# A change to a kernel

A Trainium2 kernel in raw Bass. Each change is traced through the code before it is run; then its result is given, and at the end why.

## The inputs

From the reference program:

~~~python
D_MODEL = 1024
BATCH = 1
SEQ = 256
DEPTH = 1
RET_HEADS = 4
RET_QK_DIM = 128
RET_V_DIM = 256
RET_CHUNK = 128
RET_QK_W = RET_HEADS * RET_QK_DIM
RET_V_W = RET_HEADS * RET_V_DIM
NA_HEADS = 8
NA_HEAD_DIM = 64
NA_W = NA_HEADS * NA_HEAD_DIM
GRID_W = 64
NA_WIN_ROWS = 8
NA_WIN_COLS = 16
NA_Q_BLOCK_COLS = 16
NA_K_BLOCK_COLS = 32
NA_REL_ROWS = 2 * NA_WIN_ROWS - 1
NA_REL_COLS = 2 * NA_WIN_COLS - 1
D_FF = 2816
RMS_EPS = 1e-6
ROPE_BASE = 10000.0
NEG_INF = -1e30
MIX_SPLITS = (RET_QK_W, RET_QK_W, RET_V_W, RET_V_W, NA_W, NA_W, NA_W, D_MODEL, D_MODEL)
MIX_IN_W = sum(MIX_SPLITS)
DEPTH_2 = 2
N_MIXERS = 2
N_MOBA_LAYERS = (DEPTH_2 + 1) // 2
N_DIFF_LAYERS = DEPTH_2 // 2
MOBA_HEAD_DIM = 64
MOBA_HEADS = D_MODEL // MOBA_HEAD_DIM
MOBA_BLOCK = 256
MOBA_TOPK = 3
MOBA_Q_CHUNK = 16
DIFF_HEAD_DIM = 64
DIFF_HEADS = D_MODEL // (2 * DIFF_HEAD_DIM)
DIFF_Q_BLOCK = 128
D_FF_2 = 4 * D_MODEL
ROPE_THETA = 500000.0
MOBA_ROT = MOBA_HEAD_DIM // 4
LN_EPS = 1e-5
def setup_inputs(seed=0):
    out = dict(first_inputs(seed))
    for name, value in second_inputs(seed + 1).items():
        if name != "x":
            out[name + "_2"] = value
    return out
def setup_inputs(seed=0):
    import zlib
    import numpy as np
    out = dict(_drawn_inputs(seed))
    spreads = {}
    factors = {'na_rel_bias': 8.0,
     'ffn2_post_norm': 3.357,
     'diff_lam_q1_2': 5.783,
     'diff_lam_k1_2': 4.168,
     'diff_lam_k2_2': 3.695,
     'diff_subln_g_2': 8.0}
    for name, (base, spread) in spreads.items():
        noise = np.random.default_rng([zlib.crc32(name.encode()), seed]).standard_normal(out[name].shape)
        drawn = base * np.exp(spread * noise) if base else spread * noise
        out[name] = __import__('jax').numpy.asarray(drawn.astype(out[name].dtype))
    for name, factor in factors.items():
        out[name] = (out[name] * factor).astype(out[name].dtype)
    return out
~~~

## The kernel

This version passes the check below. Parts that the changes do not touch are left out, as marked.

~~~python
from contextlib import ExitStack
import math
import numpy as np
import concourse.bass as bass
from concourse import mybir
ALU = mybir.AluOpType
ACT = mybir.ActivationFunctionType
AX = mybir.AxisListType
F32 = mybir.dt.float32
F32R = mybir.dt.float32r
U32 = mybir.dt.uint32
I32 = mybir.dt.int32
P = 128
SEQ = 256
NT = SEQ // P
D = 1024
KD = D // P
BANK = 512
# ... lines 19 to 128 left out
def two_blocks_kernel(nc, d, out):
    with ExitStack() as ctx:
        def sb(name, shape, dt=F32):
            return ctx.enter_context(nc.sbuf_tensor(name, shape, dt))
        def sem(name):
            return ctx.enter_context(nc.semaphore(name))
        def at(name, shape, offset):
            return nc.alloc_sbuf_tensor_at(name, shape, F32R, offset=offset)
        w_base = (nc.sbuf_base + 31) // 32 * 32
        w_raw = sb("w_raw", [P, RING, UNIT])
        lo_w = at("lo_w", [P, RING, UNIT], w_base)
        hi_w = sb("hi_w", [P, RING, UNIT], F32R)
        x = sb("x", [P, NT, D])
        xT_both = sb("xT", [P, KD, 2, SEQ], F32R)
        xT_hi, xT_lo = xT_both[:, :, 0, :], xT_both[:, :, 1, :]
        hT_hi = sb("hT_hi", [P, 4, SEQ], F32R)
        hT_lo = sb("hT_lo", [P, 4, SEQ], F32R)
        aux = sb("aux", [P, 4096])
        piece_acc = sb("piece_acc", [P, 2, BANK])
        piece_sums = sb("piece_sums", [P, 16 * N_PIECE])
        area_base = (nc.sbuf_base + 31) // 32 * 32
        area = sb("area", [P, 13824])
        hT2_hi = at("hT2_hi", [P, 4, SEQ], area_base + 4 * 8192)
        hT2_lo = at("hT2_lo", [P, 4, SEQ], area_base + 4 * 9216)
        ident = sb("ident", [P, P])
        quad = sb("quad", [P, P])
        table_in = sb("table_in", [P, 8])
        ln_eps = sb("ln_eps", [P, 1])
        root = sb("root", [P, NT])
        half_var = sb("half_var", [P, NT])
        vec_cols = sb("vec_cols", [P, 96])
        adab_cols = sb("adab_cols", [P, 96])
        mod_cols = sb("mod_cols", [P, 96])
        c_act = sb("c_act", [P, KD])
        aff_a = sb("aff_a", [P, 4, KD])
        aff_b = sb("aff_b", [P, 4, KD])
        decay = sb("decay", [P, 2 * RET_H])
        dk = sb("dk", [P, 6, 2 * RET_H])
        lam = sb("lam", [P, 4])
        subln = sb("subln", [P, P])
        na_mask = sb("na_mask", [P, GRID])
        sq = sb("sq", [P, NT, 2])
        rstd = sb("rstd", [P, NT])
        sq_x = sb("sq_x", [P, NT])
        rstd_x = sb("rstd_x", [P, NT])
        newton = sb("newton", [P, 4, 4 * NT])
        moments = sb("moments", [P, NT, 2])
        head_sq = sb("head_sq", [P, 4, NT])
        head_rstd = sb("head_rstd", [P, 4 * NT])
        head_eps = sb("head_eps", [P, 4, NT])
        head_root = sb("head_root", [P, 2, 2 * NT])
        shift = sb("shift", [P, NT])
        top = sb("top", [P, 2, 2, NT])
        total = sb("total", [P, 4, 4])
        inv = sb("inv", [P, 4])
        bst = sb("bst", [P, NT, 2, 6])
        last = sb("last", [P, 8])
        rel_dram = nc.dram_tensor("rel_scratch", (REL_USED * NA_H, GRID * P), F32, kind="Internal").ap()
        head_dram = nc.dram_tensor("head_scratch", (10, 32, 32, P), F32, kind="Internal").ap()
        na_dram = nc.dram_tensor("na_scratch", (NA_SENT, 16, 32, P), F32, kind="Internal").ap()
        p_dram = nc.dram_tensor("weights_scratch", (P_SENT, 24, 32, P), F32, kind="Internal").ap()
        mod_dram = nc.dram_tensor("mod_scratch", (96, P), F32, kind="Internal").ap()
        ps = ctx.enter_context(nc.psum_tensor("ps", [P, 8 * BANK], F32))
        def bank(b, n=1):
            return ps[:, b * BANK:(b + n) * BANK]
        def part(off, n, t=None):
            v = area[:, off:off + n]
            return v if t is None else v.rearrange("p (t n) -> p t n", t=t)
        act_s = part(0, NT * MLP_B, NT)
        hid = part(1024, NT * MLP_B, NT)
        zt = part(2048, NT * D, NT)
# ... lines 200 to 206 stand in the diff
        nv = part(6144, 1024, NT)
        y_nat = part(7168, 2048, NT)
        silu_rg = [part(0, 1024, NT), part(1024, 1024, NT)]
        stage = [part(7168, 1024, NT), part(8192, 1024, NT)]
        bias = [part(10240, 512, NT), part(10752, 512, NT)]
        scr = [part(11264 + 512 * i, 512) for i in range(5)]
        ret_probs, decays = scr[0:2], scr[2:4]
        decay_tmp = scr[4]
        na_scores, na_probs = scr[0], scr[1:3]
        na_probsT = [part(2048 + 512 * h, 512) for h in range(4)] + scr[3:5] + [part(9216 + 512 * h, 512) for h in range(2)]
        na_turned_P = [aux[:, 3072 + 512 * i:3584 + 512 * i] for i in range(2)]
        late_queries, late_turned = [part(0, 1024), part(1024, 1024)], [part(8192, 1024), part(3072, 1024)]
        q2T = [v.rearrange("p (t c n) -> p c t n", c=4, t=NT) for v in late_queries]
        moba_k2T = [part(2048, 1024, 4), part(3072, 1024, 4)]
        diff_k2T = [aux[:, 3072:4096].rearrange("p (c n) -> p c n", c=4), moba_k2T[1]]
        v2 = part(4096, 2048, NT)
        stage2 = [part(6144, 1024, NT), part(7168, 1024, NT)]
        o2 = part(8192, 2048, NT)
        probs = [part(10240, 768), part(11008, 768)]
        moba_probsT = part(11776, 768)
        moba_sent = [part(9216, 768), aux[:, 3072:3840], part(8192, 768), part(9216, 768)]
        probs_w, diff_probsT = part(11776, 384), part(12160, 384)
        rope2_t = [part(12544 + 128 * i, 128, NT) for i in range(4)]
        causal = part(13056, 3 * P)
        rot2 = part(13440, 4 * 8 * ROT).rearrange("p (c t n) -> p c t n", c=2, t=NT)
        vec_rows, later_rows, adab_rows = area[0:32, 0:P], area[0:64, 4608:4608 + P], area[0:96, 4608 + P:4608 + 2 * P]
        rel = area[0:REL_USED * NA_H, 11264 - P:11264]
        mod_rows = piece_acc[0:96, 0, 0:P]
        row_a, row_g, row_b = (aux[:, i * D:(i + 1) * D] for i in range(3))
        ffn_hT = [(hT_hi, hT_lo, 0), (hT_hi, hT_lo, 2), (hT2_hi, hT2_lo, 0)]
        mlp_hT = [(hT_hi, hT_lo, 0), (hT2_hi, hT2_lo, 0)]
        turned_hT = [(hT_hi, hT_lo, 0), (hT_hi, hT_lo, 2), (hT2_hi, hT2_lo, 0), (hT2_hi, hT2_lo, 2)]
        turned_lo, turned_sum, turned_sq = part(0, 512, 2), part(512, 512, 2), part(1024, 512, 2)
        relu_t = [aux[:, 1024 + 512 * i:1536 + 512 * i] for i in range(2)]
        rot1 = aux[:, 2048:2304].rearrange("p (c t n) -> p c t n", c=2, t=NT)
        rope1_t = [aux[:, 2304 + 256 * i:2560 + 256 * i] for i in range(4)]
        row_ffn = part(12288, D)
        lam_in, lam_prod = part(4096, 4 * HD, 4), part(4096 + 4 * HD, HD)
        ada_mlp = part(4096, 2 * UNIT)
        squares_of = aux[:, 3584:4096].rearrange("p (t n) -> p t n", t=NT)
        quarter_f32 = [aux[:, 3072:3584], aux[:, 3584:4096]]
        sq_dump = part(0, 4 * BANK, 4)
        head_squares = piece_acc[:, 1, :].rearrange("p (t n) -> p t n", t=NT)
        w_landed = [sem(f"w_landed{i}") for i in range(RING)]
        w_hi, w_lo, w_used = sem("w_hi"), sem("w_lo"), sem("w_used")
        act_done, hid_done = sem("act_done"), sem("hid_done")
        hidT, hidT_hi, hidT_lo = sem("hidT"), sem("hidT_hi"), sem("hidT_lo")
        up_low, up_sum, up_sq = sem("up_low"), sem("up_sum"), sem("up_squared")
        turned_hi_done, turned_lo_done = sem("turned_hi"), sem("turned_lo")
        part_done = sem("part_done")
        sq_done = sem("sq_done")
        shift_done = sem("shift_done")
        x_quarter, z_quarter = sem("x_quarter"), sem("z_quarter")
        xT_done, xT_out, xT_lo_done = sem("xT_done"), sem("xT_out"), sem("xT_lo_done")
        var_done, root_done = sem("var_done"), sem("root_done")
        xT_pair, xT_lo_pair = sem("xT_pair"), sem("xT_lo_pair")
        z_half, xT_half = sem("z_half"), sem("xT_half")
        third_part_taken = sem("third_part_taken")
        xT_hi_pair, xT_hi_done = sem("xT_hi_pair"), sem("xT_hi_done")
        norm_in, norm_root = sem("norm_in"), sem("norm_root")
        chunksT = sem("chunksT")
        ch_act, ch_lo = sem("ch_act"), sem("ch_lo")
        x_new = sem("x_new")
        xsq_done, rstd_x_done = sem("xsq_done"), sem("rstd_x_done")
        proj_out = sem("proj_out")
        rot_done, headT, headT_out = sem("rot_done"), sem("headT"), sem("headT_out")
        head_turned, head_saved, head_landed = sem("head_turned"), sem("head_saved"), sem("head_landed")
# ... lines 274 to 499 left out
        def _(pe):
# ... lines 501 to 835 left out
            def ret_scores(h):
                pe.wait_ge(head_landed, 2 * 16)
# ... lines 838 to 856 left out
            def na_scores_of(pair):
                pe.wait_ge(head_landed, 4 * 16)
# ... lines 859 to 1080 left out
        def _(act):
# ... lines 1082 to 1270 left out
                        split_hi(u0 + 11 + 2 * j)
                low_part(N_TURN - 1)
                split_hi(u0 + 31)
                turned_hi(N_TURN - 1)
                split_hi(u0 + 32)
                if u0 == U_MLP1:
                    split_hi(u0 + 33)
                    split_hi(u0 + 34)
            act.dma_start(ident[:, :], d["ident"]).then_inc(ld_ident, 16)
            act.dma_start(vec_rows[0:KD, :], d["ffn1_pre_norm"].rearrange("o (k p) -> (o k) p", p=P)).then_inc(ld_gain, 16)
            act.wait_ge(table_zero, 2)
            act.activation(table_in[:, 1:2], table_in[:, 0:1], ACT.Copy)
            f1 = vec_cols[:, C_F1:C_F1 + KD]
            act.wait_ge(vec_out, 1)
            act.wait_ge(xT_done, 1)
            for c in (2, 3):
                src = ps[:, first_chunk(c):first_chunk(c) + P]
                act.activation(xT_hi[:, c, tile(0)], src, ACT.Copy, scale=f1[:, c:c + 1]).then_inc(first_x_hi, 1)
            act.wait_ge(first_landed, 32)
            for k in range(2):
                cols = slice(k * BANK, (k + 1) * BANK)
                act.activation(hi_w[:, 0, cols], w_raw[:, 0, cols], ACT.Copy).then_inc(first_hi, 1)
            act.wait_ge(w_landed[0], 32)
            for k, done in ((2, first_hi), (3, w_hi)):
                cols = slice(k * BANK, (k + 1) * BANK)
                act.activation(hi_w[:, 0, cols], w_raw[:, 0, cols], ACT.Copy).then_inc(done, 1)
            quarter_out(0, 0, 1, f1)
            quarter_out(0, 1, 1, f1)
            act.wait_ge(w_landed[ring_slot(1)], landed(1))
            for k in range(2):
                cols = slice(k * BANK, (k + 1) * BANK)
                act.activation(hi_w[:, 1, cols], w_raw[:, 1, cols], ACT.Copy).then_inc(first_hi, 1)
            act.activation(hi_w[:, 1, UNIT // 2:UNIT], w_raw[:, 1, UNIT // 2:UNIT], ACT.Copy).then_inc(w_hi, 1)
            split_hi(2)
            for t in range(NT):
                x_squares(-1, t)
            for u in range(3, AHEAD):
                split_hi(u)
            act.wait_ge(vec_out, 2)
            act.activation(c_act[:, :], vec_cols[:, C_C:C_C + KD], ACT.Silu).then_inc(c_done, 1)
            swiglu(U_FFN1, B_FFN1, 1, small_vectors)
            after_rms(S_FFN1, U_MIX, vec_cols[:, C_MIX:C_MIX + KD])
            def mix_out(b):
                name, j = MIX_BLOCKS[b]
                act.wait_ge(w_used, U_MIX + 2 * b + 2)
                if b == 0:
                    act.wait_ge(rstd_x_done, 2)
                if b in (2, 3):
                    act.wait_ge(head_turned, b - 1)
                if name == "rg" and j == 0:
                    act.wait_ge(ret_s, RET_H)
                if name == "gr":
                    act.wait_ge(gated, 2)
                if name == "gn":
                    act.wait_ge(ret_y, RET_H)
                    act.wait_ge(at_o, 4)
                func = {"rg": ACT.Silu, "gr": ACT.Sigmoid, "gn": ACT.Sigmoid}.get(name, ACT.Copy)
                col = slice(j * BANK, (j + 1) * BANK)
                for t in range(NT):
                    dst = {"rq": stage[0][:, t, :], "rk": stage[1][:, t, :], "nq": stage[0][:, t, :],
                           "nk": stage[1][:, t, :], "rv": v_nat[:, t, col], "nv": nv[:, t, :],
                           "rg": silu_rg[j][:, t, :], "gr": g_ret[:, t, col], "gn": g_na[:, t, col]}[name]
                    ins = act.activation(dst, bank(4 + 2 * (b % 2) + t), func, scale=rstd_x[:, t:t + 1])
                ins.then_inc(proj_out, 1)
            u = U_MIX
            for slot in range(2 * N_MIX):
                if slot % 2 == 0 and slot >= 2:
                    mix_out(slot // 2 - 1)
# ... lines 1339 to 1345 stand in the diff
                    act.wait_ge(ret_y, h + 1)
                    act.wait_ge(ret_sq, h)
                    if h >= 2:
                        act.wait_ge(ret_out, h - 1)
                    for t in range(NT):
                        off = (2 + h % 2) * BANK + t * RET_DV
                        ins = act.activation(squares_of[:, t, :], ps[:, off:off + RET_DV], ACT.Square,
                                             accum_out=head_sq[:, h % 2, t:t + 1])
                    ins.then_inc(ret_sq, 1)
                if slot in (5, 6, 10, 11):
                    h = (5, 6, 10, 11).index(slot)
                    act.wait_ge(exponent_done, h + 1)
                    act.activation(decays[h % 2], decays[h % 2], ACT.Exp).then_inc(decay_done, 1)
                if 0 <= slot - 15 < NA_H:
                    h = slot - 15
                    act.wait_ge(at_m, h + 1)
                    if h >= 2:
                        act.wait_ge(na_turned, h - 1)
                    for t in range(NT):
                        ins = act.activation(na_probs[h % 2][:, t * SEQ:(t + 1) * SEQ], na_scores[:, t * SEQ:(t + 1) * SEQ],
                                             ACT.Exp, scale=-1.0, bias=top[:, 0, 0, t:t + 1],
                                             accum_out=total[:, h % 2, t:t + 1])
                    ins.then_inc(at_e, 1)
                for pair in {21: (0,), 23: (1,), 25: (2, 3)}.get(slot, ()):
                    off = NA_BANK[pair] * BANK
                    act.wait_ge(at_o, 2 * pair + 2)
                    act.activation(hT_hi[:, pair, :], ps[:, off:off + SEQ], ACT.Copy).then_inc(ch_act, 1)
# ... lines 1373 to 1382 stand in the diff
                split_hi(u + slot + AHEAD)
            chunk_his(CH_MERGED, 4, lambda k: 6 * BANK + k * SEQ, hT_hi, 0)
            for slot in range(2 * N_MIX + 5, 2 * N_MIX + 7):
                split_hi(u + slot + AHEAD)
            chunk_his(CH_MERGED + 4, 4, lambda k: k * SEQ, xT_hi, 4)
            split_hi(U_FFN2 + 1)
            after_rms(S_MIX, U_FFN2, vec_cols[:, C_F2:C_F2 + KD])
            swiglu(U_FFN2, B_FFN2, 3)
            after_rms(S_FFN2, U_MOBA, aff_a[:, 0, :], aff_b[:, 0, :])
            def attention(u0, pb, hb, ab, ch_o, diff):
                tb = ab - P_SENT - NA_SENT
                k2T = diff_k2T if diff else moba_k2T
                def project_out(b):
                    name, j = QKV_BLOCKS[b]
                    n = 2 * j + (name == "k")
                    act.wait_ge(w_used, u0 + 2 * b + 2)
                    if n == 2 and name == "q":
                        act.wait_ge(head_turned, 6 + hb // 2 + 1)
                    if n == 3 and name == "k":
                        act.wait_ge(headT, hb // 2 + 1)
                    for t in range(NT):
                        dst = v2[:, t, j * BANK:(j + 1) * BANK] if name == "v" else stage2[n % 2][:, t, :]
                        ins = act.activation(dst, bank(4 + 2 * (b % 2) + t), ACT.Copy)
                    ins.then_inc(proj_out, 1)
                def weights_out(c):
                    act.wait_ge(at_t, tb + c + 1)
                    if not diff and c == P_SENT:
                        act.wait_ge(p_saved, 64 * P_SENT)
                    act.wait_ge(at_o, ab + c)
                    n = 3 * P if diff else 6 * P
                    dst = diff_probsT if diff else moba_probsT
                    act.activation(dst[:, 0:n], ps[:, 2 * BANK:2 * BANK + n], ACT.Copy).then_inc(at_p, 1)
                def exps(c):
                    act.wait_ge(at_m, ab + c + 1)
                    if diff and c >= 4:
                        act.wait_ge(at_w, c - 3)
                    elif not diff and c >= 4:
                        act.wait_ge(at_shares, c - 3)
                    for e in range(2):
                        for t, cols in enumerate([slice(0, P), slice(P, 3 * P)]):
                            pr = probs[c % 2][:, e * 3 * P:(e + 1) * 3 * P][:, cols]
                            ins = act.activation(pr, pr, ACT.Exp, scale=-1.0, bias=top[:, c % 2, e, t:t + 1],
                                                 accum_out=total[:, c % 4, 2 * e + t:2 * e + t + 1])
                    ins.then_inc(at_e, 1)
                def squares(c):
                    act.wait_ge(at_o, ab + c + 1)
                    act.wait_ge(at_sq, c)
                    act.wait_ge(at_out, c)
                    for t in range(NT):
                        off = 3 * BANK + SEQ + t * P
                        ins = act.activation(head_squares[:, t, 0:P], ps[:, off:off + P], ACT.Square,
                                             accum_out=head_sq[:, c % 4, t:t + 1])
                    ins.then_inc(at_sq, 1)
                def modulation_rows(n):
                    act.wait_ge(mod_T, n + 1)
                    rows, off = (32, 3 * BANK + SEQ) if n else (64, 3 * BANK)
                    act.activation(mod_rows[0:rows, :], ps[0:rows, off:off + P], ACT.Copy).then_inc(mod_row, 1)
                def norm_root_of(n):
                    act.wait_ge(norm_in, n + 1)
                    act.activation(head_root[:, n, :], head_sq[:, 2 * n:2 * n + 2, :].rearrange("p c t -> p (c t)"),
                                   ACT.Sqrt, scale=1.0 / P).then_inc(norm_root, 1)
                def pair_his(n):
                    base = PAIR_BANK[n] * BANK
                    chunk_his(ch_o + 2 * n, 2, lambda k: base + k * SEQ, xT_hi, 2 * n)
                def output_hi(c):
                    act.wait_ge(at_o, ab + c + 1)
                    act.activation((hT_hi if c < 4 else xT_hi)[:, c, :], ps[:, 3 * BANK + SEQ:4 * BANK], ACT.Copy)\
# ... lines 1450 to 1545 left out
        def _(vec):
# ... lines 1547 to 1830 left out
            def swiglu(u0, b0, first, p0, n_pieces, between=None, sums=None):
# ... lines 1832 to 1847 left out
                for i in range(N_FF - 2):
# ... lines 1849 to 1851 left out
                    if piece is not None and i > 0:
                        piece_half(piece, 0, aux)
                    hidden_lo(b, i, 2, ffn_hT[i % 3])
                    if piece is not None and i == 0:
                        piece_half(piece, 0, aux)
                    if piece is not None:
                        piece_half(piece, 1, aux)
# ... lines 1859 to 2040 left out
            for slot in range(2 * N_MIX):
# ... lines 2042 to 2064 left out
                       .then_inc(na_shares, 1)
                    if h < NA_SENT:
                        vec.wait_ge(na_shares, h + 1)
                        if h >= 2:
                            vec.wait_ge(na_saved, 64 * (h - 1))
                        vec.transpose(na_turned_P[h % 2].rearrange("p (m t k) -> p m t k", m=NT, t=NT),
                                      na_probs[h % 2].rearrange("p (t m k) -> p m t k", m=NT, t=NT))\
                           .then_inc(na_turned, 1)
                if slot == 4:
                    later_vectors()
                if slot in (2, 4):
                    n = slot // 2 - 1
                    vec.wait_ge(proj_out, PB_MIX + n + 1)
                    if n == 1:
                        vec.wait_ge(rot_done, 1)
                    for t in range(NT):
                        rows = stage[n][:, t, :].rearrange("p (h c n) -> p h c n", h=RET_H, c=2)
                        a, b = rows[:, :, 0, :], rows[:, :, 1, :]
                        cos, sin = (rot1[:, i, t, :].unsqueeze(1).broadcast_to([P, RET_H, 64]) for i in range(2))
                        tm = [rope1_t[i].rearrange("p (h n) -> p h n", h=RET_H) for i in range(4)]
                        vec.tensor_tensor(tm[0], a, cos, ALU.mult)
                        vec.tensor_tensor(tm[1], b, sin, ALU.mult)
                        vec.tensor_tensor(tm[2], a, sin, ALU.mult)
                        then(vec.tensor_tensor(tm[3], b, cos, ALU.mult))
                        vec.tensor_tensor(a, tm[0], tm[1], ALU.subtract)
                        ins = vec.tensor_tensor(b, tm[2], tm[3], ALU.add)
                        if t == 0:
                            then(ins)
                    ins.then_inc(rot_done, 1)
                if slot in (2, 4, 6, 8):
                    n = slot // 2 - 1
                    vec.wait_ge(proj_out, PB_MIX + n + 1)
                    if n < 2:
                        vec.wait_ge(rot_done, n + 1)
                    if n >= 1:
                        vec.wait_ge(head_saved, 64 * n)
                    vec.transpose(turned, stage[n % 2].rearrange("p t n -> p (t n)")).then_inc(head_turned, 1)
                if 0 <= slot - 9 < RET_H:
                    h = slot - 9
                    vec.wait_ge(ret_s, h + 1)
                    vec.wait_ge(decay_done, h + 1)
                    if h >= 2:
                        vec.wait_ge(ret_y, h - 1)
                    vec.scalar_tensor_tensor(out=ret_probs[h % 2], in0=bank(h % 2), scalar=RET_DK ** -0.5,
                                             in1=decays[h % 2], op0=ALU.mult, op1=ALU.mult).then_inc(ret_p, 1)
                if slot in (5, 6, 10, 11):
                    h = (5, 6, 10, 11).index(slot)
                    if h >= 2:
                        vec.wait_ge(ret_p, h - 1)
                    then(vec.tensor_scalar(decay_tmp, relu_t[0], decay[:, h:h + 1], None, ALU.mult))
                    vec.scalar_tensor_tensor(out=decays[h % 2], in0=relu_t[1], scalar=decay[:, RET_H + h:RET_H + h + 1],
                                             in1=decay_tmp, op0=ALU.mult, op1=ALU.add).then_inc(exponent_done, 1)
                if 0 <= slot - 11 < RET_H:
                    h = slot - 11
                    vec.wait_ge(ret_sq, h + 1)
                    rsqrt(head_rstd[:, 0:NT], head_sq[:, h % 2, :], NT, 1.0 / RET_DV, RMS_EPS)
                    for t in range(NT):
                        off = (2 + h % 2) * BANK + t * RET_DV
                        ins = vec.tensor_scalar(y_nat[:, t, h * RET_DV:(h + 1) * RET_DV], ps[:, off:off + RET_DV],
                                                head_rstd[:, t:t + 1], None, ALU.mult)
                    ins.then_inc(ret_out, 1)
                if slot in (16, 18):
                    j = slot // 2 - 8
                    vec.wait_ge(proj_out, PB_MIX + 8 + j)
                    vec.wait_ge(ret_out, RET_H)
                    col = slice(j * BANK, (j + 1) * BANK)
                    vec.tensor_tensor(y_nat[:, :, col], y_nat[:, :, col], silu_rg[j], ALU.mult).then_inc(gated, 1)
# ... lines 2132 to 2139 stand in the diff
                    vec.wait_ge(ch_act, CH_NA + pair + 1)
                    vec.tensor_tensor(hT_lo[:, pair, :], ps[:, off:off + SEQ], hT_hi[:, pair, :].bitcast(F32),
                                      ALU.subtract).then_inc(ch_lo, 1)
                split_lo(U_MIX + slot + AHEAD)
            def both(first):
                return bank(first, 2).rearrange("p (t n) -> p t n", t=NT)
            u = U_MIX + 2 * N_MIX
            cols = [slice(0, BANK), slice(BANK, 2 * BANK)]
# ... lines 2148 to 2154 stand in the diff
            split_lo(u + AHEAD)
            for n in range(2):
                vec.wait_ge(w_used, u + n + 1)
                vec.wait_ge(proj_out, PB_MIX + N_MIX)
                vec.tensor_tensor(g_na[:, :, cols[n]], g_na[:, :, cols[n]], both(6 - 2 * n), ALU.mult)\
                   .then_inc(half_merged, 1)
                split_lo(u + n + 1 + AHEAD)
            split_lo(u + 3 + AHEAD)
            def merge(n):
                vec.wait_ge(w_used, u + 4 + 2 * n)
                vec.wait_ge(half_merged, n + 1)
                then(vec.tensor_tensor(g_ret[:, :, cols[n]], g_ret[:, :, cols[n]], both(2 * n), ALU.mult))
                vec.tensor_tensor(g_ret[:, :, cols[n]], g_ret[:, :, cols[n]], g_na[:, :, cols[n]], ALU.add)\
                   .then_inc(merged, 1)
            merge(0)
            split_lo(u + 4 + AHEAD)
            chunk_los(CH_MERGED, 4, lambda k: 6 * BANK + k * SEQ, hT_hi, hT_lo, 0)
            split_lo(u + 5 + AHEAD)
            merge(1)
            split_lo(u + 6 + AHEAD)
            chunk_los(CH_MERGED + 4, 4, lambda k: k * SEQ, xT_hi, xT_lo, 4)
            split_lo(u + 7 + AHEAD)
            after_rms(S_MIX, U_FFN2, row_a, 1.0)
            swiglu(U_FFN2, B_FFN2, 0, PIECES[0], PIECES[1], sums=first_modulation)
            after_rms(S_FFN2, U_MOBA, row_ffn, 0.5)
            def attention(u0, pb, hb, ab, ch_o, diff):
                tb = ab - P_SENT - NA_SENT
                k2T = diff_k2T if diff else moba_k2T
                def rotate(n):
                    buf = stage2[n % 2]
                    vec.wait_ge(proj_out, pb + 3 * (n // 2) + n % 2 + 1)
                    if n == 0:
                        vec.wait_ge(ld_tab, 16 * 5)
                    vec.wait_ge(rot_done, hb + 2 + n)
                    rows = buf.rearrange("p t (h n) -> p t h n", n=HD)
                    a, b = rows[:, :, :, 0:ROT], rows[:, :, :, ROT:2 * ROT]
                    cos, sin = (rot2[:, i, :, :].rearrange("p t (h n) -> p t h n", n=ROT) for i in range(2))
                    tm = [r.rearrange("p t (h n) -> p t h n", n=ROT) for r in rope2_t]
                    vec.tensor_tensor(tm[0], a, cos, ALU.mult)
                    vec.tensor_tensor(tm[1], b, sin, ALU.mult)
                    vec.tensor_tensor(tm[2], a, sin, ALU.mult)
                    then(vec.tensor_tensor(tm[3], b, cos, ALU.mult))
                    vec.tensor_tensor(a, tm[0], tm[1], ALU.subtract)
                    vec.tensor_tensor(b, tm[2], tm[3], ALU.add).then_inc(rot_done, 1)
                    if n in (0, 2):
                        vec.wait_ge(rot_done, hb + 2 + n + 1)
                        vec.transpose(late_turned[n // 2], buf.rearrange("p t n -> p (t n)")).then_inc(head_turned, 1)
                def heads_out(n):
                    if n in (0, 2):
                        return
                    vec.wait_ge(headT, hb // 2 + n // 2 + 1)
                    vec.tensor_copy(k2T[n // 2], bank(0, 2).rearrange("p (c n) -> p c n", c=4)).then_inc(headT_out, 1)
                def scores(c):
                    vec.wait_ge(at_s, ab + c + 1)
                    if c >= 1:
                        vec.wait_ge(at_e, ab + c - 1)
                    if diff and c >= 2:
                        vec.wait_ge(at_w, c - 1)
                    elif not diff and 2 <= c < P_SENT + 2:
                        vec.wait_ge(p_turned, c - 1)
                    elif not diff and c >= 2:
                        vec.wait_ge(at_t, tb + c - 1)
                    for e in range(2):
                        for t, cols in enumerate([slice(0, P), slice(P, 3 * P)]):
                            ins = vec.tensor_tensor_reduce(
                                out=probs[c % 2][:, e * 3 * P:(e + 1) * 3 * P][:, cols], in0=bank(e)[:, cols],
                                in1=causal[:, cols], scale=-HD ** -0.5, scalar=3.0e38, op0=ALU.add, op1=ALU.min,
# ... lines 2222 to 2381 left out
            after_ln(S_MOBA, U_MLP1)
            mlp(U_MLP1, B_MLP1, T_MLP1, S_MOBA, PIECES[0] + PIECES[1])
            after_ln(S_MLP1, U_DIFF)
            attention(U_DIFF, PB_DIFF, 4, NA_H + 8, CH_DIFF_O, True)
            after_ln(S_DIFF, U_MLP2)
            mlp(U_MLP2, B_MLP2, T_MLP2, S_DIFF)
            finish()
        @block.gpsimd
        def _(pool):
            def vector(dst, src):
                pool.dma_start(dst, src).then_inc(ld_vec2, 16)
            pool.memset(rel[:, :], 0.0).then_inc(rel_zero, 1)
            pool.wait_ge(first_landed, 32)
            for col, name in ((C_MIX, "mix_pre_norm"), (C_F2, "ffn2_pre_norm"), (C_C, "c_2")):
                pool.dma_start(vec_rows[col:col + KD, :], d[name].rearrange("o (k p) -> (o k) p", p=P)).then_inc(ld_vec, 16)
            def const(dst, src):
                pool.dma_start(dst, src).then_inc(ld_const, 16)
            def row(dst, src):
                pool.dma_start(dst, src.to_broadcast([P, D])).then_inc(ld_row, 16)
            ada = [d["ada_w_2"][layer].rearrange("(k p) n -> p k n", p=P) for layer in range(2)]
            def modulation(p0, n, buf):
                for p in range(p0, p0 + n):
                    layer, i = p // (N_PIECE // 2), p % (N_PIECE // 2)
                    for half in range(2):
                        if p >= 1:
                            pool.wait_ge(mod_step, KD * (p - 1) + 4 * half + 4)
                        dst = buf[:, half * UNIT:(half + 1) * UNIT].rearrange("p (k n) -> p k n", k=4)
                        pool.dma_start(dst, ada[layer][:, 4 * half:4 * half + 4, i * BANK:(i + 1) * BANK])\
                            .then_inc(mod_landed[half], 16)
            pool.wait_ge(w_lo, AHEAD)
            const(decay[:, 0:RET_H], d["ret_decay_fwd"].to_broadcast([P, RET_H]))
            const(decay[:, RET_H:2 * RET_H], d["ret_decay_bwd"].to_broadcast([P, RET_H]))
            for i, name in enumerate(("diff_lam_q1_2", "diff_lam_k1_2", "diff_lam_q2_2", "diff_lam_k2_2")):
                const(lam_in[:, i, :], d[name].to_broadcast([P, HD]))
            const(subln[:, :], d["diff_subln_g_2"].to_broadcast([P, P]))
            const(na_mask[:, :], d["na_mask"])
            const(quad[:, :], d["quad"])
            vector(later_rows[0:32, :], d["ln_g_2"].rearrange("l j (k p) -> (l j k) p", p=P))
            vector(later_rows[32:64, :], d["ln_b_2"].rearrange("l j (k p) -> (l j k) p", p=P))
            vector(adab_rows[:, :], d["ada_b_2"].rearrange("l (k p) -> (l k) p", p=P))
            pool.wait_ge(w_lo, RING + 1)
            modulation(0, 4, aux)
            row(row_ffn, d["ffn1_post_norm"])
            modulation(4, PIECES[0] - 4, aux)
            pool.wait_ge(rel_zero, 1)
            pad = GRID - 1 - REL_C // 2
            for h in range(NA_H):
                pool.dma_start(rel[h * REL_USED:(h + 1) * REL_USED, pad:pad + REL_C],
                               d["na_rel_bias"][0, h, 8 - GRID_R:7 + GRID_R, :]).then_inc(rel_in, 16)
            pool.wait_ge(rel_in, 16 * NA_H)
            pool.dma_start(rel_dram.rearrange("r (q c) -> r q c", c=P),
                           rel.unsqueeze(1).broadcast_to([REL_USED * NA_H, GRID, P])).then_inc(rel_out, 16)
            pool.wait_ge(rel_out, 16)
            def bias_of(h):
                if h >= 2:
                    pool.wait_ge(at_m, h - 1)
                if h >= 1:
                    pool.wait_ge(bias_in, 64 * h)
                for r in range(GRID_R):
                    src = bass.AP(tensor=rel_dram.tensor, offset=(h * REL_USED + GRID_R - 1 - r) * GRID * P + GRID - 1,
                                  ap=[[P - 1, GRID], [GRID * P, GRID_R], [1, GRID]])
                    rows = slice((r % 2) * GRID, (r % 2 + 1) * GRID)
                    dst = bias[h % 2][rows, r // 2, :].rearrange("p (k c) -> p k c", c=GRID)
                    pool.dma_start(dst, src).then_inc(bias_in, 16)
            def heads_saved(n, src):
                pool.wait_ge(head_turned, n + 1)
                for a in range(4):
                    rows = slice(32 * a, 32 * a + 32)
# ... lines 2450 to 2460 stand in the diff
            for i in range(2):
                pool.dma_start(relu_t[i], d["relu_t"][i]).then_inc(ld_tab, 16)
            pool.dma_start(rot1.rearrange("p c t n -> p (c t n)"), d["rot1"]).then_inc(ld_tab, 16)
            for h in range(2):
                bias_of(h)
            for n in range(4):
# ... lines 2467 to 2476 stand in the diff
            modulation(PIECES[0], PIECES[1], aux)
            pool.wait_ge(x_quarter, quarter(S_FFN2, 1, 1))
            pool.dma_start(causal, d["causal"]).then_inc(ld_tab, 16)
            pool.dma_start(rot2.rearrange("p c t n -> p (c t n)"), d["rot2"]).then_inc(ld_tab, 16)
            pool.wait_ge(mod_row, 1)
            pool.dma_start(mod_dram[0:64, :], mod_rows[0:64, :]).then_inc(mod_st, 16)
            pool.wait_ge(mod_st, 16)
            for n, s in enumerate((S_MOBA, S_MLP1, S_DIFF, S_MLP2)):
                layer, j = n // 2, n % 2
                r0 = 48 * layer + 24 * j + 16
                row(row_a, mod_dram[r0:r0 + KD, :].rearrange("k p -> (k p)").unsqueeze(0))
                row(row_g, d["ln_g_2"][layer, j:j + 1, :])
                row(row_b, d["ln_b_2"][layer, j:j + 1, :])
                if s == S_MLP2:
                    continue
                if s == S_MOBA:
                    pool.wait_ge(z_quarter, 1)
                    modulation(PIECES[0] + PIECES[1], PIECES[2], ada_mlp)
                pool.wait_ge(x_new, NT * (n + 1))
                if s == S_MLP1:
                    pool.wait_ge(mod_row, 2)
                    pool.dma_start(mod_dram[64:96, :], mod_rows[0:32, :]).then_inc(mod_st, 16)
                    pool.wait_ge(mod_st, 32)
            z = zt[:, 0, half_cols(1)]
            pool.wait_ge(ld_row, 16 * 3 * (S_MLP2 - S_MOBA + 2))
            pool.wait_ge(side_normed, 1)
            pool.tensor_tensor(z, z, row_g[:, half_cols(1)], ALU.mult).then_inc(side_gated, 1)
            pool.wait_ge(side_gated, 1)
            pool.tensor_tensor(x[:, 0, half_cols(1)], z, row_b[:, half_cols(1)], ALU.add).then_inc(side_fin, 1)
def _tables():
    tok = np.arange(SEQ)
    tables = {"ident": np.eye(P, dtype=np.float32), "quad": np.tile(np.eye(32, dtype=np.float32), (4, 4))}
    qc = np.arange(P) % GRID
    start = np.clip(qc - 8, 0, GRID - 16)
    kc = np.arange(GRID)
    inside = (kc[None, :] >= start[:, None]) & (kc[None, :] < start[:, None] + 16)
    tables["na_mask"] = np.where(inside, 0.0, NEG).astype(np.float32)
    tri = np.where(np.arange(P)[None, :] <= np.arange(P)[:, None], 0.0, NEG).astype(np.float32)
    tables["causal"] = np.concatenate([tri, np.zeros_like(tri), tri], axis=1)
    dist = np.stack([tok[None, :] - (np.arange(P)[:, None] + P * m) for m in range(NT)], axis=1).reshape(P, NT * SEQ)
    tables["relu_t"] = np.stack([np.maximum(dist, 0), np.maximum(-dist, 0)]).astype(np.float32)
    def rotary(inv):
        ang = tok.astype(np.float32)[:, None] * inv[None, :]
        cs = np.stack([np.cos(ang), np.sin(ang)]).astype(np.float32)
        return cs.reshape(2, NT, P, -1).transpose(2, 0, 1, 3)
    lin = np.linspace(0.0, 1.0, RET_DK // 2, dtype=np.float32)
    tables["rot1"] = rotary((1.0 / (np.float32(10000.0) ** lin)).astype(np.float32)).reshape(P, -1)
    inv2 = np.float32(500000.0) ** (-np.arange(0, 2 * ROT, 2, dtype=np.float32) / np.float32(2 * ROT))
    r2 = rotary(inv2.astype(np.float32))
    tables["rot2"] = np.tile(r2[:, :, :, None, :], (1, 1, 1, 8, 1)).reshape(P, -1)
    return {k: np.ascontiguousarray(v) for k, v in tables.items()}
def kernel(**inputs):
    import concourse.bacc as bacc
    from concourse.bass_utils import run_bass_kernel_spmd as run
    nc = bacc.Bacc("TRN2", target_bir_lowering=False, num_devices=1)
    arrays, aps = {}, {}
    for name, value in {**inputs, **_tables()}.items():
        a = np.ascontiguousarray(value)
        arrays[f"in_{name}"] = a
        aps[name] = nc.dram_tensor(f"in_{name}", a.shape, mybir.dt.from_np(a.dtype), kind="ExternalInput").ap()
    out = nc.dram_tensor("out_0", (1, SEQ, D), F32, kind="ExternalOutput").ap()
    two_blocks_kernel(nc, aps, out)
    return run(nc, [arrays], core_ids=[0]).results[0]["out_0"]
~~~

## The check

Each version is built for the chip and then run in the instruction-level simulator with its race detector on. The run must end, and the outputs must be finite and agree with the reference within bounds. A version can fail by a data race, a semaphore race, a deadlock, NaN or inf, wrong values, a read of memory that it has not written, or a refusal by the build. The simulator fills memory that was never written with NaN and refuses most reads of bytes that still belong to an earlier tile.

## Change 1, to the kernel above

~~~diff
--- before.py
+++ after.py
@@ -200,7 +200,7 @@
         mix_heads = [part(off, 1024) for off in (0, 1024, 4096, 5120)]
         qT, kT, nqT, nkT = [v.rearrange("p (t c n) -> p c t n", c=4, t=NT) for v in mix_heads]
         turned = part(9216, 1024)
-        y_landed = [aux[:, 1024 + 1024 * j:2048 + 1024 * j] for j in range(2)]
+        y_rows = [aux[:, 1024 + 1024 * j:2048 + 1024 * j] for j in range(2)]
         g_ret = part(0, 2048, NT)
         v_nat = part(2048, 2048, NT)
         g_na = v_nat
@@ -1339,7 +1339,6 @@
                 if NA_SENT <= slot - 17 < NA_H:
                     h = slot - 17
                     act.wait_ge(at_t, h - NA_SENT + 1)
-                    act.wait_ge(head_saved, 64 * 6)
                     act.activation(na_probsT[h], bank(2), ACT.Copy).then_inc(at_p, 1)
                 if 0 <= slot - 11 < RET_H:
                     h = slot - 11
@@ -1373,10 +1372,10 @@
                 split_hi(u + slot + AHEAD)
             mix_out(N_MIX - 1)
             for j in range(2):
-                act.wait_ge(head_landed, 16 * (4 + j + 1))
+                act.wait_ge(head_landed, 16 * 6)
                 for t in range(NT):
                     dst = xT_hi[:, 4 * j:4 * j + 4, tile(t)]
-                    src = y_landed[j].rearrange("p (t c n) -> p t c n", c=4, t=NT)[:, t]
+                    src = y_rows[j].rearrange("p (t c n) -> p t c n", c=4, t=NT)[:, t]
                     ins = act.activation(dst, src, ACT.Copy)
                 ins.then_inc(ch_act, 4)
             for slot in range(2 * N_MIX, 2 * N_MIX + 5):
@@ -2132,8 +2131,7 @@
                 if slot in (17, 19):
                     j = slot // 2 - 8
                     vec.wait_ge(gated, j + 1)
-                    vec.wait_ge(head_saved, 64 * (4 + j))
-                    vec.transpose(turned.rearrange("p (t n) -> p t n", t=NT), y_nat[:, :, j * BANK:(j + 1) * BANK])\
+                    vec.transpose(y_rows[j].rearrange("p (t n) -> p t n", t=NT), y_nat[:, :, j * BANK:(j + 1) * BANK])\
                        .then_inc(head_turned, 1)
                 for pair in {21: (0,), 23: (1,), 25: (2, 3)}.get(slot, ()):
                     off = NA_BANK[pair] * BANK
@@ -2148,7 +2146,7 @@
             for j in range(2):
                 vec.wait_ge(ch_act, CH_RET + 4 * j + 4)
                 for t in range(NT):
-                    src = y_landed[j].rearrange("p (t c n) -> p t c n", c=4, t=NT)[:, t]
+                    src = y_rows[j].rearrange("p (t c n) -> p t c n", c=4, t=NT)[:, t]
                     hi, lo = (x_part[:, 4 * j:4 * j + 4, tile(t)] for x_part in (xT_hi, xT_lo))
                     ins = vec.tensor_tensor(lo, src, hi.bitcast(F32), ALU.subtract)
                 ins.then_inc(ch_lo, 4)
@@ -2450,11 +2448,11 @@
                     pool.dma_start(head_dram[n].rearrange("y i k -> i y k")[:, :, rows],
                                    src[rows, :].rearrange("p (y j) -> p y j", j=32)).then_inc(head_saved, 16)
             def heads_loaded(n, dst):
-                pool.wait_ge(head_saved, 64 * (n + 1))
                 pool.dma_start(dst.rearrange("p (x n) -> p x n", n=P),
                                head_dram[n].rearrange("(x b) i n -> (b i) x n", b=4)).then_inc(head_landed, 16)
             def heads_exchanged(n, src, dst):
                 heads_saved(n, src)
+                pool.wait_ge(head_saved, 64 * (n + 1))
                 heads_loaded(n, dst)
             pool.wait_ge(mod_step, KD * PIECES[0])
             row(row_a, d["mix_post_norm"])
@@ -2467,10 +2465,11 @@
                 heads_exchanged(n, turned, mix_heads[n])
             for h in range(2, NA_H):
                 bias_of(h)
-                if h in (4, 6):
-                    heads_saved(2 + h // 2, turned)
-                if h in (5, 7):
-                    heads_loaded(1 + (h + 1) // 2, y_landed[(h - 5) // 2])
+            for j in range(2):
+                heads_saved(4 + j, y_rows[j])
+            pool.wait_ge(head_saved, 64 * 6)
+            for j in range(2):
+                heads_loaded(4 + j, y_rows[j])
             pool.wait_ge(x_quarter, quarter(S_MIX, 1, 1))
             row(row_ffn, d["ffn2_post_norm"])
             pool.wait_ge(xT_lo_done, quarter(S_FFN2, 1, 1))
~~~

### Trace

1. Hunks in order.
- `y_landed` becomes `y_rows`: the same aux columns, j=0 at 1024:2048 and j=1 at 2048:3072.
- ACT drops `wait_ge(head_saved, 64 * 6)` before writing `na_probsT[h]` for h >= NA_SENT.
- ACT's `head_landed` wait is now 96 for both j (was 80, 96), and it reads `y_rows[j]`.
- VectorE at slots 17 and 19 drops `head_saved` 256/320 and transposes into `y_rows[j]`, not `turned`.
- VectorE's low-part subtraction reads `y_rows[j]`.
- Pool: the `head_saved` wait moves from `heads_loaded` into `heads_exchanged`.
- Pool: saves 4 and 5 now follow `bias_of(7)`; one wait on 384 comes next, then both loads, in place.

2. Does the new transpose have the right shape and place? `y_rows[0].rearrange("p (t n) -> p t n", t=NT)` is [128, 2, 512] in F32, the same as `turned` had and the same as `y_nat[:, :, 0:512]`. Both operands are SBUF from partition 0, and the output is 1024 words per partition. Slot 17 gives j = 8 - 8 = 0 and slot 19 gives j = 9 - 8 = 1. The operands are legal and within aux's 4096 columns.

3. Which tenants of aux 1024:3072 are still live at slot 17? `relu_t` takes 1024:2048, `rot1` 2048:2304, and `rope1_t` 2304:3328. The printed readers of `relu_t` are the VectorE exponent instructions at slots 5, 6, 10 and 11. The last one increments `exponent_done` to 4, ACT waits for it and raises `decay_done`, and VectorE at slot 12 (h=3) waits `decay_done` 4. So the last read has completed, with an explicit chain, before slot 17.

4. For `y_rows[1]`: `rot1` and `rope1_t` are last used in slot 4's rotation. Slot 4 then waits `rot_done` 2 before its own transpose. The final instruction raises that semaphore, and each reader precedes it on an in-order engine. `na_turned_P` starts at 3072 and `squares_of` at 3584, both outside. The row area `row_a` ends at 1024. The region is free.

5. The pool's own writes to aux: `modulation(0, 4, aux)` and the following pieces are consumed before `wait_ge(mod_step, KD * PIECES[0])`, after which the pool loads `relu_t` and `rot1`. `modulation(PIECES[0], PIECES[1], aux)` comes after `x_quarter` of S_MIX, which lies behind the merged output. `row_g` and `row_b` come later still. None can overwrite the early transpose.

6. Source side: `gated` reaches j+1 after the multiply on `y_nat` columns j; slot 17 or 19 waits for that. For j=1 the multiply is in slot 18, waited at 19 by `gated` 2. The Trainium skill's "VectorE: DVE Perf Modes" says that the DRAIN after each DVE op does not by itself make a same-engine read-after-write safe; here the semaphore is present.

7. Can the pool save too early or read half-written rows? `heads_saved(4, y_rows[0])` waits `head_turned` 5. Slots 2, 4, 6 and 8 give 1 to 4, slot 17 gives 5, slot 19 gives 6. Save 5 waits 6. Correct.

8. In-place load: saves 4 and 5 are eight DMAs of 16. Four exchanges leave 256, and the eight bring 384. The pool waits exactly `64 * 6` before either load. The skill page "DMA: Bandwidth & Descriptors" says only the full count shows that data landed; 384 is the full total, so no share of either save is outstanding. That orders both the reads of `y_rows` against the loads' writes and the writes of `head_dram[4]` and `[5]` against their reads. Partial counts cannot stand in, because no seventh save raises `head_saved`.

9. The first four exchanges: n=0 saves, waits 64, loads; n=3 waits 256 and loads. The wait moved with its caller, so nothing is lost. VectorE's waits 64, 128 and 192 at slots 4, 6 and 8 before rewriting `turned` remain.

10. ACT's consumer: loads 4 and 5 are now issued back to back on one semaphore. Had ACT kept 80 for j=0, load 5's increments could have filled the count. It now waits 96 for both, the total of six loads, so both landed. VectorE's subtraction waits `ch_act` `CH_RET + 4 * j + 4`, which follows ACT's read after that wait. Layout "p (t c n)" is unchanged.

11. PE's older waits: can `head_landed` 64 be reached by a piece of load 4 in place of load 3? Load 4 needs `head_turned` 6 and `at_m` 6 through `bias_of(7)`. Those masked scores follow PE's NA scores, which begin only after `head_landed` 64. Load 4 cannot be in flight then.

12. The removed ACT wait is the subtle one. `na_probsT` entries 6 and 7 are 9216:10240, exactly `turned`. Formerly saves 4 and 5 read those bytes; now saves 0 to 3 do, and VectorE writes there last at slot 8. NA_SENT's value is left out. Is save 3 complete when ACT writes? ACT waits `at_t`, the result of transposing NA probabilities, which descend from `at_e`, `at_m` and NA scores. Scores wait `head_landed` 64, and load 3 was issued only after `head_saved` 256. So every read of `turned` has ended. Entries 4 and 5 sit in scr[3:5] and were never saved by `head_saved`; `decays[1]` and `decay_tmp` are governed by the retention chain, not by this wait.

13. Does the later pool position make a cycle? `bias_of(7)` needs `at_m` 6 and `bias_in` 448. VectorE no longer waits for any save after slot 8, and ACT's slot loop no longer waits for saves 4 and 5. Thus `at_m` reaches 6 without the pool's later work. Then saves need `head_turned` 6, given at slot 19, and the loads release ACT after `mix_out(N_MIX - 1)`. ACT's `ch_act` order, NA chunks first and then retention, is unchanged. PE's lines there are left out, but NA output and the last projections did not formerly depend on ACT's retention copies, since those came after the same `mix_out`.

14. Names: the printed uses of `y_landed` are all replaced. `turned` remains defined and used. No allocation grows.

15. Weighing: the riskiest access is the transpose into aux over `relu_t` while the table might be live, closed by slot 12's wait on `decay_done` 4. Next is the load over its own save source, closed by `wait_ge(head_saved, 64 * 6)`. The dropped ACT wait is covered by load 3's dependence on save 3. No fault follows from the printed lines; the residual risk is a hidden tenant of aux in the omitted parts. The forecast is a pass.

Verdict before the run: it passes the check (chance of passing: 88 in 100).

### Result

The version passed the check.

## Why change 1 passed

A near version failed with a semaphore race:

~~~text
SemaphoreRace: Activation (I-7266) waits for semaphore $150 head_landed >= 80, which can be met by Pool (I-11014) (incremented it to 80) and also by Pool (I-11015) (incremented it to 96): on hardware the wait may pass after either.
~~~

From that version to this one:

~~~diff
--- before.py
+++ after.py
@@ -1373,5 +1373,5 @@
             mix_out(N_MIX - 1)
             for j in range(2):
-                act.wait_ge(head_landed, 16 * (4 + j + 1))
+                act.wait_ge(head_landed, 16 * 6)
                 for t in range(NT):
                     dst = xT_hi[:, 4 * j:4 * j + 4, tile(t)]
~~~

The easiest place to break is the pair of back-to-back loads, `heads_loaded(4 + j, y_rows[j])`, sharing `head_landed`. Four exchanges leave it at 64 and the two loads add 32, so ACT's `act.wait_ge(head_landed, 16 * 6)` asks for the whole 96 and passes only when both have landed.

The near version kept `16 * (4 + j + 1)`, which is 80 at j=0. Its message names Pool I-11014 (to 80) and I-11015 (to 96) as both able to meet that wait. These are likely the loads of `y_rows[0]` and `y_rows[1]`. Nothing waits between their issues. The deciding rule is in the message. The DMA skill page warns likewise that two DMAs in flight on one semaphore can fill a count early.

The kernel before change 1 also used 80, but there load 5 was issued only after `pool.wait_ge(head_saved, 64 * (n + 1))` with n=5, which is 384. That wait covers save 5, which was queued behind load 4. That queue position alone does not order load 5's increments after load 4's.

The other new hazard, loading over the bytes being saved, is closed by the pool's `wait_ge(head_saved, 64 * 6)`. Four exchanges give 256 and eight save DMAs bring 384. Omitting that wait is not run.

On a chip. No chip run of this version is shown, and a pass in the simulator leaves that open.

The trace in hindsight. The forecast was right. Step 10 decided it: it named 80 as fillable by load 5 and 96 as the total, exactly the near version's fault. Step 8 closes the in-place load.

Step 13 is false in "VectorE no longer waits for any save after slot 8": the slot loop still holds `vec.wait_ge(na_saved, 64 * (h - 1))` for heads below NA_SENT. The true fact is that no printed `head_saved` wait remains there. No printed Pool line increments `na_saved`, and the run ended, so the no-cycle conclusion stands.

Step 13 also rested on left-out PE lines, and step 15 left a hidden tenant of aux open. The pass settles both in the simulator only.

To carry over. When DMAs that share one semaphore are moved so that they are issued back to back, recheck each consumer's intermediate count; wait for a total that includes every increment that is ordered neither after the wait nor after the increments it counts. When a load reuses its save's source, check that the full save count is awaited first.
